# A change to a kernel

A Trainium2 kernel in raw Bass. Each change is traced through the code before it is run; then its result is given, and at the end why.

## The inputs

From the reference program:

~~~python
D_MODEL = 1024
BATCH = 1
SEQ = 512
DEPTH = 1
DEC_BATCH = 1
DEC_SEQ = 32
PAST_LEN = 512
CHUNK = 64
HEAD_DIM = 64
A_HEADS = 8
A_KV = 2
A_GROUP = A_HEADS // A_KV
WINDOW = 128
WIN_CHUNKS = WINDOW // CHUNK
BAND = (WIN_CHUNKS + 1) * CHUNK
B_HEADS = 8
B_KV = 2
B_GROUP = B_HEADS // B_KV
IDX_HEADS = 8
IDX_DIM = 64
TOPK_MAX = 256
Q_BLOCK = 128
N_BUCKETS = 32
MAX_DIST = 128
PLE_DIM = 256
N_GROUPS = 4
EXP_PER_GROUP = 8
N_EXPERTS = N_GROUPS * EXP_PER_GROUP
TOP_K_IN_GROUP = 2
D_EXPERT = 512
MOE_BLOCK = 128
EPS = 1e-6
ATTN_SCALE = HEAD_DIM ** -0.5
IDX_SCALE = IDX_DIM ** -0.5
IDX_HEAD_SCALE = IDX_HEADS ** -0.5
A_Q_W = A_HEADS * HEAD_DIM
A_KV_W = A_KV * HEAD_DIM
B_Q_W = B_HEADS * HEAD_DIM
B_KV_W = B_KV * HEAD_DIM
IDX_Q_W = IDX_HEADS * IDX_DIM
IN_WIDTHS = (A_Q_W, A_KV_W, A_KV_W, B_Q_W, B_KV_W, B_KV_W, IDX_Q_W, IDX_DIM, IDX_HEADS, D_MODEL, D_MODEL)
IN_SPLITS = tuple(int(v) for v in np.cumsum(IN_WIDTHS)[:-1])
IN_W = int(sum(IN_WIDTHS))
~~~

The reference program's inputs, by name, type and shape:

~~~text
x_prompt: float32 [1, 512, 1024]
x_sample: float32 [1, 32, 1024]
cache_win_k: float32 [1, 1, 128, 2, 64]
cache_win_v: float32 [1, 1, 128, 2, 64]
cache_k: float32 [1, 1, 512, 2, 64]
cache_v: float32 [1, 1, 512, 2, 64]
cache_idx_k: float32 [1, 1, 512, 64]
p_prompt: float32 [1, 1, 512, 256]
p_sample: float32 [1, 1, 32, 256]
rel_bias: float32 [32, 16]
g_attn: float32 [1, 1024]
w_in: float32 [1, 1024, 4168]
attn_sink: float32 [1, 8]
w_branch_a: float32 [1, 512, 1024]
w_branch_b: float32 [1, 512, 1024]
w_out: float32 [1, 1024, 1024]
g_ffn: float32 [1, 1024]
w_group: float32 [1, 1024, 4]
b_group: float32 [1, 4]
w_router: float32 [1, 1024, 32]
b_router: float32 [1, 32]
w_up: float32 [1, 32, 1024, 512]
w_gate: float32 [1, 32, 1024, 512]
w_down: float32 [1, 32, 512, 1024]
g_ple: float32 [1, 1024]
w_ple_gate: float32 [1, 1024, 1024]
w_ple: float32 [1, 256, 1024]
g_final: float32 [1024]
~~~

## The kernel

This version passes the check below. Parts that the changes do not touch are left out, as marked.

~~~python
from contextlib import ExitStack
import math
import numpy as np
import concourse.bass as bass
from concourse import mybir
F32 = mybir.dt.float32
BF16 = mybir.dt.bfloat16
F32R = mybir.dt.float32r
I32 = mybir.dt.int32
U32 = mybir.dt.uint32
ALU = mybir.AluOpType
ACT = mybir.ActivationFunctionType
AX = mybir.AxisListType.X
P = 128
D = 1024
KD = D // P
NP = 512
NS = 32
NT = NP + NS
HALF = NT // 2
TILES = 5
ROWS = [P, P, P, P, NS]
PAD = TILES * P
PAST = 512
CHUNK = 64
HD = 64
HEADS = 8
KV = 2
HG = HEADS // KV
# ... lines 30 to 35 left out
TW = 256
# ... lines 37 to 40 left out
QW = 256
CHUNKS = 2 * D // QW
EPS = 1e-6
BIG = -1e37
# ... lines 45 to 59 left out
C_QA, C_KVA, C_QB, C_KVB, C_IQ, C_IK, C_GA, C_GB = 0, 512, 768, 1280, 1536, 2048, 2120, 3144
# ... lines 61 to 84 left out
        self.slot, self.fill, self.by, self.out, self.before = slot, fill, by, out, before
# ... lines 86 to 89 left out
        before = (order[n - slots].by, order[n - slots].out) if n >= slots else None
# ... lines 91 to 95 left out
WIDE, WIDE_DONE = ring(
# ... lines 97 to 101 left out
NARROW, NARROW_DONE = ring(
    [('table', 'dve')] + [(('ikw', t), 'dve') for t in range(TILES)]
    + [(('kvb', t), 'act') for t in range(TILES)] + [(('kva', t), 'act') for t in range(TILES)], 2)
UNITS, GROUP_OF, GROUP_UNITS, SET_OF, SET_LAST = [], [], [], [], []
# ... lines 106 to 134 left out
def _program(nc, A, ctx):
    free_from = [(nc.sbuf_base + 31) // 32 * 32]
    twins = {}
    def twin(v, stage, lo, hi):
        t = nc.alloc_sbuf_tensor_at(name=f"{v.name}_{stage}_{lo}", shape=[P, hi - lo], dtype=F32R,
                                    offset=address[v.name] + 4 * lo)
        twins.setdefault((v.name, stage), []).append((lo, hi, t))
# ... lines 142 to 147 left out
    def rounded(v, stage="merge"):
        at = v.offset - v.offset // v.ap[0][0] * v.ap[0][0]
        for lo, hi, t in twins[(v.tensor.name, stage)]:
            if lo <= at < hi:
                return bass.AP(tensor=t, offset=v.offset // v.ap[0][0] * (hi - lo) + at - lo,
                               ap=[[hi - lo, v.ap[0][1]]] + [list(x) for x in v.ap[1:]])
    def sem(name):
        return ctx.enter_context(nc.semaphore(name))
    x_nat = sb("x_nat", [P, TILES, D])
    hT = sb("hT", [P, KD, PAD])
    xf = sb("xf", [P, TILES, D])
# ... lines 159 to 161 left out
    before = sb("before", [P, P], BF16)
# ... lines 163 to 167 left out
    sink_in = sb("sink_in", [P, HEADS])
    stat = sb("stat", [P, 4, 10, HEADS])
    wts = sb("wts", [P, TILES, 2])
    slot_i = sb("slot_i", [P, TILES, 2], U32)
    over_i = sb("over_i", [1, OVER + 1], I32)
    arena = sb("arena", [P, 35700])
    assert free_from[0] <= nc.sbuf_usable_end
    for v in (hT, xf):
        for stage in ("merge", "gate"):
# ... lines 177 to 182 stand in the diff
        n = int(np.prod(dims)) * (2 if dt == BF16 else 4) // 4
        lo = int(kb * 256)
        assert lo + n <= 35700
        v = arena[:, lo:lo + n]
        v = v.bitcast(dt) if dt != F32 else v
        names = "abcd"[:len(dims)]
        if len(dims) == 1:
            return v
        return v.rearrange(f"p ({' '.join(names)}) -> p {' '.join(names)}",
                           **{k: d for k, d in zip(names[1:], dims[1:])})
    slab = [at(0, [KD, 512]), at(16, [KD, 512])]
    slab_ikw = at(16, [KD, IKW])
    slab_kvb = at(24, [KD, 256])
    slab_kva = at(16, [KD, 256])
    toep = at(32.5, [3, 16, TW], BF16)
# ... lines 198 to 200 left out
    ikT = at(68.5, [NP + PAST + NS])
    msk = at(73, [P + 256 + 384 + 512 + PAST + NS], BF16)
    MSK = {0: (0, P), 1: (P, 256), 2: (P + 256, 384), 3: (P + 640, 512), 's': (P + 1152, PAST + NS)}
    qx = at(80, [HEADS, NT])
    qb = at(97.5, [HEADS, NT])
    score = at(115, [4, PAST + NS])
    rl = at(124, [3, PAST + NS])
    pT_sb = [at(115 + 8 * k, [KV, 4, 2, P]) for k in range(2)]
    pT_s = [at(115 + 8 * k, [KV, 5, P]) for k in range(2)]
    pr = [at(131 + 2.125 * k, [PAST + NS]) for k in range(3)]
    zero = at(135, [D])
    tab = at(124, [DIST])
    tab2 = at(125.5, [DIST])
    tabp = at(127, [3, DIST], BF16)
    onehot = at(115, [DIST])
# ... lines 216 to 221 stand in the diff
    ik_n = kv[:, 2560:3200].rearrange("p (t n) -> p t n", t=TILES)
    iw_n = kv[:, 3200:3240].rearrange("p (t n) -> p t n", t=TILES)
    ca_k, ca_v = kv[:, 3240:3368], kv[:, 3368:3496]
    cb_k = kv[:, 3496:4008].rearrange("p (t n) -> p t n", t=4)
    cb_v = kv[:, 4008:4520].rearrange("p (t n) -> p t n", t=4)
    ci_k = kv[:, 4520:5032].rearrange("p (t r n) -> p t r n", t=4, r=2)
    xff = xf[:, :, :].rearrange("p t n -> p (t n)")
    oT = [xff[:, 0:4 * NT].rearrange("p (h n) -> p h n", h=4), xff[:, 4 * NT:8 * NT].rearrange("p (h n) -> p h n", h=4)]
# ... lines 230 to 233 left out
    hT_hi = at(80, [KD, NT])
    oT_hi = [at(24, [4, NT]), at(97.5, [4, NT])]
    mT = at(56.5, [KD, NT])
    mT_hi = [oT_hi[0][:, m, :] for m in range(4)] + [at(88.25, [4, NT])[:, m, :] for m in range(4)]
    sg = [at(74, [NT]), at(76.25, [NT])]
# ... lines 239 to 260 left out
    hb = hT[:, :, :].rearrange("p c t -> p (c t)")
# ... lines 262 to 277 left out
    pT = at(80, [2, NT])
    x3n = [at(84.5, [D]), at(88.5, [D])]
    h3_hi = [at(128, [KD, P]), at(132, [KD, P])]
    ps = ctx.enter_context(nc.psum_tensor("ps", [P, 8, 512], F32))
    def wide(slot):
        return ps[:, 2 * slot:2 * slot + 2, :].rearrange("p b n -> p (b n)")
    def by_half(v):
        return v.rearrange("p (a n) -> p a n", a=2)
    def banks(w, lo=0, hi=P):
        return w[lo:hi].rearrange("p (a n) -> p a n", a=2)[:, :, 0:HALF]
    ys = nc.dram_tensor("expert_rows", [SLOTS, D], F32, kind="Internal").ap()
    toep_d = nc.dram_tensor("toeplitz", [3, 16, P, DIST], BF16, kind="Internal").ap()
    x_in = [sem(f"x_in{t}") for t in range(TILES)]
    consts_in = sem("consts_in")
    table_in = sem("table_in")
    slab_in = {n: sem(f"slab_in_{n}") for n in ['iq', 'ikw', 'kvb', 'qb', 'kva', 'qa']}
# ... lines 294 to 300 stand in the diff
    dve_step, act_step, pool_step = sem("dve_step"), sem("act_step"), sem("pool_step")
    nrm_set, squares, rstd_ready = sem("nrm_set"), sem("squares"), sem("rstd_ready")
    xn_ready = {"dve": sem("xn_ready_dve"), "act": sem("xn_ready_act")}
    tabp_ready = sem("tabp_ready")
    relu_ready, relu_used = sem("relu_ready"), sem("relu_used")
    masks_ready, toep_ready = sem("masks_ready"), sem("toep_ready")
# ... lines 307 to 337 left out
    w_in = A['w_in'][0].rearrange("(p c) n -> p c n", c=KD)
    def tok(t):
        return slice(t * P, t * P + ROWS[t])
    block = ctx.enter_context(nc.Block())
    @block.sync
    def _(sp):
        def load(dst, src, s):
            sp.dma_start(dst, src).then_inc(s, 16)
# ... lines 346 to 348 left out
        for n, g in enumerate(['g_attn', 'g_ffn', 'g_ple']):
# ... lines 350 to 352 left out
        load(slab[0], w_in[:, :, C_IQ:C_IQ + 512], slab_in['iq'])
        load(slab_ikw, w_in[:, :, C_IK:C_IK + IKW], slab_in['ikw'])
        load(slab_kvb, w_in[:, :, C_KVB:C_KVB + 256], slab_in['kvb'])
        sp.wait_ge(tabp_ready, 1)
        for r in range(3):
            load(toep_d[r], tabp[0:16, r, :].unsqueeze(1).to_broadcast([16, P, DIST]), toep_out)
        for by, count in NORMS[-2:]:
            sp.wait_ge(xn_ready[by], count)
        load(ca_k, A['cache_win_k'][0, 0].rearrange("s k d -> s (k d)"), cache_in)
        load(ca_v, A['cache_win_v'][0, 0].rearrange("s k d -> s (k d)"), cache_in)
        load(cb_k, A['cache_k'][0, 0].rearrange("(t s) k d -> s t (k d)", s=P), cache_in)
        load(cb_v, A['cache_v'][0, 0].rearrange("(t s) k d -> s t (k d)", s=P), cache_in)
        for r in range(2):
# ... lines 366 to 371 stand in the diff
        for hh in range(HG):
            for r in range(3):
# ... lines 374 to 383 stand in the diff
            for g in range(KV):
                load(c_br[k][g * HD:(g + 1) * HD], A[('w_branch_a', 'w_branch_b')[q // 4]][0].rearrange(
                    "(g h d) n -> g d h n", g=KV, h=HG)[g][:, :, col:col + QW], chunk_in[k])
        sp.wait_ge(wide_full, WIDE[('qa', 3)].fill)
        load_chunk(0)
        sp.wait_ge(ot_out, len(GROUP_UNITS))
        load_chunk(1)
        sp.wait_ge(rows_zeroed, 16 * ZEROINGS)
        for k in range(4):
            load(w_o[k], A['w_out'][0].rearrange("(c p) n -> p c n", p=P)[:, :, k * QW:(k + 1) * QW], w_o_in)
        sp.wait_ge(kv_stored, 16 * 10)
        load(x_nat[:, 0:4, :], A['x_prompt'][0].rearrange("(t p) n -> p t n", p=P), x_again)
        load(x_nat[0:NS, 4, :], A['x_sample'][0], x_again)
        for q in range(2, CHUNKS):
            sp.wait_ge(late_full, LATE[('b' + 'ab'[(q - 2) // 4], (q - 2) % 4 * 2 + 1)].fill)
# ... lines 399 to 404 left out
        sp.wait_ge(late_full, LATE[('out', 4)].fill)
        for e in range(PLACES):
            load_gu(e, e)
            if e == 2:
                sp.wait_ge(late_full, LATE['logits'].fill)
            load_dn(e, e)
        def next_expert(k, e):
            sp.wait_ge(gu_done, e - (PLACES - 1))
            load_gu(k, e)
            sp.wait_ge(dn_done, e - (PLACES - 1))
            load_dn(k, e)
        with sp.Fori(0, BODIES - 1) as i:
# ... lines 417 to 420 left out
        sp.wait_ge(gu_done, EXPERTS - PLACES + 1)
        sp.wait_ge(ye_stored[1], 32 * PAIRS)
        load(w_pg, A['w_ple_gate'][0].rearrange("(p c) n -> p c n", c=KD), w_pg_in)
        sp.wait_ge(dn_done, EXPERTS)
        n_over = sp.value_load(over_i[0:1, OVER:OVER + 1], min_val=0, max_val=OVER)
        with sp.If(n_over > 0):
            with sp.Fori(0, n_over) as k:
                sp.wait_ge(ov['stored'], k * 32 + 32)
                e = sp.value_load(over_i[0:1, bass.ds(k, 1)], min_val=0, max_val=EXPERTS - 1)
# ... lines 430 to 432 left out
        sp.wait_ge(ov['stored'], n_over * 32 + 32)
        for s in range(2):
            sp.wait_ge(ye_stored[s], 32 + 32 * PAIRS)
# ... lines 436 to 438 left out
        for t in range(TILES):
            sp.wait_ge(yo_ready, t + 1)
            dst = A['y_prompt'][0, t * P:(t + 1) * P, :] if t < 4 else A['y_sample'][0]
            sp.dma_start(dst, yo[t][0:ROWS[t], :]).then_inc(y_stored[t % 2], 16)
        sp.wait_ge(y_stored[0], 48)
        sp.wait_ge(y_stored[1], 32)
    @block.gpsimd
    def _(pool):
        n = [0]
        def link(ins):
            n[0] += 1
            ins.then_inc(pool_step, 1)
            pool.wait_ge(pool_step, n[0])
        link(pool.memset(ident[:, :], 0.0))
        link(pool.affine_select(out=ident[:, :], in_=ident[:, :], compare_op=ALU.not_equal, fill=1.0, base=0,
                                pattern=[[-1, P]], channel_multiplier=1))
        link(pool.memset(onesb[:, :], 1.0))
        link(pool.tensor_copy(identb[:, :], ident[:, :]))
        link(pool.affine_select(out=before[:, :], in_=onesb[:, :], compare_op=ALU.is_gt, fill=0.0, base=0,
                                pattern=[[1, P]], channel_multiplier=-1))
        pool.memset(hT[:, :, NT:PAD], 0.0)
# ... lines 460 to 467 stand in the diff
            pool.dma_start(ys[bass.ds(i * P, P), :], zero).then_inc(rows_zeroed, 16)
        pool.dma_start(ys[SLOTS // P * P:SLOTS, :], zero[0:SLOTS % P, :]).then_inc(rows_zeroed, 16)
        def store(dst, src):
            pool.dma_start(dst, src).then_inc(kv_stored, 16)
# ... lines 472 to 477 stand in the diff
            store(A[nm + '_sample'][0, 0].rearrange("s k d -> s (k d)"), kv_b[0:NS, 4, c:c + P])
        pool.wait_ge(narrow_out['act'], NARROW[('kva', 4)].out)
# ... lines 480 to 487 stand in the diff
        for k in range(8):
            pool.wait_ge(o_high, k + 1)
            low(oT[k // 4][:, k % 4, :], oT_hi[k // 4][:, k % 4, :]).then_inc(o_split, 1)
        pool.wait_ge(rows_zeroed, 16 * ZEROINGS)
# ... lines 492 to 496 left out
        for t in range(TILES):
            for k in range(2):
                pool.indirect_dma_start(yg[0:ROWS[t], t, k, :], None, ys, bass.IndirectOffsetOnAxis(
                    ap=slot_i[0:ROWS[t], t, k:k + 1], axis=0)).then_inc(gathered[t], 16)
        for t in range(TILES - 1):
            r = ROWS[t]
            pool.wait_ge(last_out['act'], LAST[('gate', t)].out)
            link(pool.tensor_tensor(sgl[t][0:r, :], sgl[t][0:r, :], xf[0:r, t, :], ALU.mult))
            pool.tensor_tensor(x_nat[0:r, t, :], x_nat[0:r, t, :], sgl[t][0:r, :], ALU.add).then_inc(x4_ready, 1)
    @block.tensor
    def _(pe):
        def open_slot(plan, name, out):
            u = plan[name]
            if u.before:
                pe.wait_ge(out[u.before[0]], u.before[1])
            return u.slot
        def project(slot, lhs, n_lhs, s_in, col):
            w = wide(slot)
            for c in range(KD):
# ... lines 516 to 530 stand in the diff
                mm = pe.matmul(dst[0:ROWS[t], 0:n], hT[:, c, tok(t)], s[:, c, 0:n], start=c == 0, stop=c == KD - 1)
            return mm
        pe.wait_ge(consts_ready, 1)
        for t in range(TILES):
            w = wide(open_slot(WIDE, ('xT', t), wide_out)).rearrange("p (c t) -> p c t", c=KD)
            pe.wait_ge(xn_ready[NORMS[t][0]], NORMS[t][1])
            r = ROWS[t]
            for c in range(KD):
                mm = pe.transpose(w[:, c, 0:r], xf[0:r, t, c:D:KD], ident[0:r, 0:r])
            mm.then_inc(wide_full, 1)
        pe.wait_ge(table_in, 32)
        open_slot(NARROW, 'table', narrow_out)
        pe.matmul(ps[0:16, 6, 0:DIST], relb[0:BUCKETS, :], onehot[0:BUCKETS, :], start=True, stop=True)\
            .then_inc(narrow_full, 1)
        pe.wait_ge(slab_in['iq'], 16)
        pe.wait_ge(wide_out['dve'], WIDE[('xT', 4)].out)
        for m in range(4):
            slot = open_slot(WIDE, ('iq', m), wide_out)
            project(slot, lambda c: slab[0][:, c, m * P:(m + 1) * P], P, None, 0).then_inc(wide_full, 1)
        pe.wait_ge(slab_in['ikw'], 16)
        for t in range(TILES):
            slot = open_slot(NARROW, ('ikw', t), narrow_out)
            by_token(ps[:, 6 + slot, :], slab_ikw, IKW, t).then_inc(narrow_full, 1)
        w = wide(open_slot(WIDE, ('ikT', 'p'), wide_out))
        pe.wait_ge(narrow_out['dve'], NARROW[('ikw', 4)].out)
        for t in range(4):
            mm = pe.transpose(w[:, t * P:(t + 1) * P], ik_n[:, t, :], ident[:, :])
        mm.then_inc(wide_full, 1)
        w = wide(open_slot(WIDE, ('ikT', 's'), wide_out))
# ... lines 560 to 562 left out
        pe.transpose(w[:, PAST:PAST + NS], ik_n[0:NS, 4, :], ident[0:NS, 0:NS]).then_inc(wide_full, 1)
        pe.wait_ge(wide_out['act'], WIDE[('iq', 3)].out)
        pe.wait_ge(wide_out['dve'], WIDE[('ikT', 's')].out)
        for b in BLOCKS:
            for h in range(HEADS):
                w = wide(open_slot(WIDE, ('dots', b, h), wide_out))
                if b == 's':
                    pe.matmul(w[0:NS, 0:PAST], qx[:, h, NP:NT], ikT[:, NP:NP + PAST], start=True, stop=True)
                    mm = pe.matmul(w[0:NS, PAST:PAST + NS], qx[:, h, NP:NT], ikT[:, NP + PAST:NP + PAST + NS],
                                   start=True, stop=True)
# ... lines 573 to 583 stand in the diff
                mm = pe.transpose(w[:, t * P:(t + 1) * P], kv_n[:, t, 0:P], ident[:, :])
            mm.then_inc(wide_full, 1)
            w = wide(open_slot(WIDE, ('k' + br + 'T', 's'), wide_out))
            past = PAST if br == 'b' else WIN
# ... lines 588 to 597 stand in the diff
        def scores(u):
            br, b, j = UNITS[u]
            if u >= 2:
# ... lines 601 to 606 stand in the diff
            n = unit_keys(br, b)
            q, kT = (qx, kaT) if br == 'a' else (qb, kbT)
            for lo in range(0, n, 512):
                hi = min(n, lo + 512)
                if b == 's':
                    for hh in range(HG):
                        pe.matmul(w[32 * hh:32 * hh + NS, lo:hi], q[:, 2 * hh + j, NP:NT], kT[:, NP + lo:NP + hi],
                                  start=True, stop=False)
                else:
                    k0 = P * (b + 1) - n
                    pe.matmul(w[:, lo:hi], q[:, j, tok(b)], kT[:, k0 + lo:k0 + hi], start=True, stop=False)
            wb = WIN + NS if b == 's' else min(n, TW)
            for r in range(3):
                if b == 's':
                    tp = toep_s[:, r, 2 * (br == 'b') + j, :]
                else:
                    hd = HEADS * (br == 'b') + (j % 2) * HG + j // 2
                    tp = toep[:, r, hd, TW - wb:TW]
                cuts = sorted({n - wb, n} | {c for c in (512,) if n - wb < c < n})
                for lo, hi in zip(cuts, cuts[1:]):
                    mm = pe.matmul(w[:, lo:hi], identb[:, :], tp[:, lo - (n - wb):hi - (n - wb)], start=False,
                                   stop=br == 'a' and r == 2)
            if br == 'b':
                m0, _ = MSK[b]
                for lo in range(0, n, 512):
                    hi = min(n, lo + 512)
                    mm = pe.matmul(w[:, lo:hi], identb[:, :], msk[:, m0 + lo:m0 + hi], start=False, stop=True)
# ... lines 634 to 687 left out
        for q in range(CHUNKS):
            k, n = q % 2, q // 4
            br = 'ab'[n]
            for j in range(2):
# ... lines 692 to 695 left out
                three(w, c_gate_hi[k], c_gate[k], cols, hT_hi, hT, KD).then_inc(late_full, 1)
# ... lines 697 to 722 left out
        def out_rows_sample():
            w = wide(open_slot(LATE, ('out', 4), late_out))
            quarters(w, mT_s, lambda q: (w_o_hi[q], w_o[q]), "merge").then_inc(late_full, 1)
        def logits_turned(part, lo, hi):
            w = wide(open_slot(LATE, ('lgT', part), late_out))
            pe.wait_ge(late_out['dve'], LATE[('hT', hi // P - 1)].out)
# ... lines 729 to 834 left out
        def project_p(t):
            w = wide(open_slot(LAST, ('pp', t), last_out))
            for q in range(4):
                dst = w[:, q * QW:(q + 1) * QW] if t < TILES - 1 else w[32 * q:32 * q + NS, 0:QW]
# ... lines 839 to 879 left out
    def _(act):
        def close(plan, name, full):
            u = plan[name]
            act.wait_ge(full, u.fill)
            return u.slot
        act.sem_inc(ye_free, 2)
        for s in range(2):
            act.sem_inc(ye_stored[s], 32)
        act.sem_inc(ov['stored'], 32)
        def load(dst, src, s):
            act.dma_start(dst, src).then_inc(s, 16)
# ... lines 891 to 895 left out
        load(sink_in[:, :], A['attn_sink'].to_broadcast([P, HEADS]), consts_in)
        act.wait_ge(nrm_set, 1)
        for t in (0, 1, 2, 4):
            act.wait_ge(x_in[t], 16)
            r = ROWS[t]
            act.activation(xf[0:r, t, :], x_nat[0:r, t, :], ACT.Square, accum_out=nrm[0:r, t:t + 1]).then_inc(squares, 1)
        act.wait_ge(rstd_ready, 1)
# ... lines 903 to 914 stand in the diff
            for h in range(HEADS):
                w = wide(close(WIDE, ('dots', b, h), wide_full))
                if n >= 3:
                    act.wait_ge(relu_used, n - 2)
# ... lines 919 to 924 stand in the diff
                slot = NARROW[('kv' + br, t)].slot
                act.wait_ge(narrow_full, NARROW[('kv' + br, t)].fill)
                act.activation(kv_n[0:ROWS[t], t, :], ps[0:ROWS[t], 6 + slot, 0:256], ACT.Copy)\
                    .then_inc(narrow_out['act'], 1)
            w = wide(close(WIDE, ('k' + br + 'T', 'p'), wide_full))
# ... lines 930 to 940 stand in the diff
            g, keys = GROUP_OF[u], unit_keys(br, b)
            act.wait_ge(max_ready, u + 1)
            if u >= 3:
                act.wait_ge(pt_full, u - 2)
            act.activation(pr[u % 3][:, 0:keys], wide(u % 2)[:, 0:keys], ACT.Exp, bias=stat[:, 0, g, j:j + 1],
                           accum_out=stat[:, 1, g, j:j + 1]).then_inc(exp_done, 1)
            if br == 'a':
                c = HEADS + j if b == 's' else j
                act.activation(stat[:, 2, g, j:j + 1], sinks[:, c:c + 1], ACT.Exp,
# ... lines 950 to 955 stand in the diff
                high(oT_hi[0][:, k - KD, :], oT[0][:, k - KD, :]).then_inc(o_high, 1)
        def chunk_highs(q):
            k = q % 2
            act.wait_ge(chunk_in[k], 48 * (q // 2 + 1))
            high(c_gate_hi[k], c_gate[k]).then_inc(chunk_high, 1)
            high(c_br_hi[k], c_br[k]).then_inc(chunk_high, 1)
        def gate(q, j):
            n = 2 * q + j
            w = wide(close(LATE, ('g' + 'ab'[q // 4], n % KD), late_full))
            if n >= 2:
                act.wait_ge(late_out['dve'], LATE[('b' + 'ab'[(n - 2) // KD], (n - 2) % KD)].out)
            act.activation(by_half(sg[n % 2]), banks(w), ACT.Sigmoid).then_inc(late_out['act'], 1)
        def merged_high(m):
            act.wait_ge(late_out['dve'], LATE[('bb', m)].out)
            high(mT_hi[m], mT[:, m, :])
            act.activation(mT_s[:, m, :], mT[:, m, NP:NT], ACT.Copy).then_inc(m_high, 1)
        def w_out_high(k):
            high(w_o_hi[k], w_o[k]).then_inc(w_o_high, 1)
        chunk_highs(0)
        act.wait_ge(ot_out, len(GROUP_UNITS))
        for q in range(CHUNKS):
# ... lines 977 to 979 left out
            else:
                act.wait_ge(w_o_in, 64)
                act.wait_ge(late_full, LATE[('bb', 5)].fill)
                for k in range(3):
                    w_out_high(k)
            if q in (1, 2):
                for k in (2 * q - 2, 2 * q - 1):
                    high(oT_hi[1][:, k, :], oT[1][:, k, :]).then_inc(o_high, 1)
# ... lines 988 to 1005 left out
        def pair(i, j):
            p = i * BODY + j
            for s in range(2):
                act.wait_ge(gu_done, p * 2 + (s + 1))
                act.activation(hid[s], ps[:, 2 + s, 0:256], ACT.Silu).then_inc(sil_done, 1)
            for s in range(2):
                act.wait_ge(dn_done, p * 2 + (s + 1))
                act.wait_ge(ye_stored[s], p * 32 + 32)
                act.activation(ye[s], ps[:, 6 + s, :], ACT.Copy).then_inc(ye_free, 1)
# ... lines 1015 to 1021 left out
        for q in range(4):
            cols = slice(q * QW, (q + 1) * QW)
            high(w_pg_hi[:, :, cols], w_pg[:, :, cols], "gate").then_inc(w_pg_high, 1)
        n_over = act.value_load(over_i[0:1, OVER:OVER + 1], min_val=0, max_val=OVER)
        with act.If(n_over > 0):
            with act.Fori(0, n_over) as k:
                act.wait_ge(ov['gu_done'], k + 1)
                act.activation(hid[0], ps[:, 2, 0:256], ACT.Silu).then_inc(ov['sil_done'], 1)
                act.wait_ge(ov['dn_done'], k + 1)
                act.wait_ge(ye_stored[0], 32 + 32 * PAIRS)
                act.activation(ye[0], ps[:, 6, :], ACT.Copy).then_inc(ov['ye_ready'], 1)
# ... lines 1033 to 1035 left out
        for half, (lo, cols) in enumerate(((0, NP), (NP, NS))):
            w = wide(close(LAST, ('pT', half), last_full)).rearrange("p (c t) -> p c t", c=2)
            act.activation(pT[:, :, lo:lo + cols], w[:, :, 0:cols], ACT.Copy).then_inc(last_out['act'], 1)
        def project_p(t):
            w = wide(close(LAST, ('pp', t), last_full))
            if t < TILES - 1:
                ins = act.activation(xf[:, t, :], w, ACT.Copy)
            else:
                for q in range(4):
                    ins = act.activation(xf[0:NS, t, q * QW:(q + 1) * QW], w[32 * q:32 * q + NS, 0:QW], ACT.Copy)
            ins.then_inc(last_out['act'], 1)
        def squares_of(t, ready, dst, col, done):
            n = ROWS[t]
            act.wait_ge(ready, t + 1)
            act.activation(dst[0:n, :], x_nat[0:n, t, :], ACT.Square, accum_out=nrm[0:n, col:col + 1]).then_inc(done, 1)
        def third_squares(t):
            if t >= 2:
                act.wait_ge(last_full, LAST[('h3T', t - 2)].fill)
# ... lines 1054 to 1059 left out
        def third_high(t):
# ... lines 1061 to 1063 left out
            if t >= 2:
                act.wait_ge(last_full, LAST[('gate', t - 2)].fill)
            high(h3_hi[t % 2], hT[:, :, tok(t)], "gate").then_inc(h3_high, 1)
# ... lines 1067 to 1076 left out
        for t in range(TILES):
# ... lines 1078 to 1083 left out
            if t < TILES - 1:
                ins = act.activation(sgl[t], w, ACT.Sigmoid)
            else:
                for q in range(4):
                    ins = act.activation(sgl[t][0:NS, q * QW:(q + 1) * QW], w[32 * q:32 * q + NS, 0:QW], ACT.Sigmoid)
            ins.then_inc(last_out['act'], 1)
# ... lines 1090 to 1096 left out
    def _(dve):
        n = [0]
        def link(ins):
            n[0] += 1
            ins.then_inc(dve_step, 1)
            dve.wait_ge(dve_step, n[0])
        def close(plan, name, full):
            u = plan[name]
            dve.wait_ge(full, u.fill)
            return u.slot
        def rstd(r, col, done=None, n=1):
# ... lines 1108 to 1111 left out
            for k in range(3):
# ... lines 1113 to 1118 left out
                ins = dve.tensor_tensor(y if k < 2 else v, y, z, ALU.mult)
                if k == 2 and done is not None:
                    ins.then_inc(done, 1)
# ... lines 1122 to 1134 left out
        for t in (1, 3):
            dve.tensor_scalar(xf[:, t, :], x_nat[:, t, :], nrm[:, t:t + 1], None, ALU.mult).then_inc(xn_ready['dve'], 1)
        dve.wait_ge(consts_in, 16 * CONSTS)
        for t in range(TILES):
            turned(wide(close(WIDE, ('xT', t), wide_full)), ROWS[t], t, 0).then_inc(wide_out['dve'], 1)
        dve.wait_ge(consts_ready, 1)
        close(NARROW, 'table', narrow_full)
        dve.tensor_copy(tab[0:16, :], ps[0:16, 6, 0:DIST]).then_inc(narrow_out['dve'], 1)
        dve.wait_ge(narrow_out['dve'], NARROW['table'].out)
        link(dve.tensor_tensor(nrm[0:16, 31:32], tab[0:16, 0:1], nrm[0:16, 30:31], ALU.mult))
        link(dve.tensor_scalar(tab[0:16, :], tab[0:16, :], nrm[0:16, 31:32], None, ALU.subtract))
        for r in range(3):
            ins = dve.tensor_copy(tabp[0:16, r, :], tab[0:16, :])
            if r == 2:
                ins.then_inc(tabp_ready, 1)
# ... lines 1150 to 1152 left out
            link(dve.tensor_tensor(tab[0:16, :], tab[0:16, :], tab2[0:16, :], ALU.subtract))
        dve.memset(msk, 0.0)
        for t in range(TILES):
            r = ROWS[t]
            slot = close(NARROW, ('ikw', t), narrow_full)
            src = ps[0:r, 6 + slot, :]
            dve.tensor_copy(ik_n[0:r, t, :].rearrange("p (a n) -> p a n", a=2),
                            src[:, 0:HD].unsqueeze(1).to_broadcast([r, 2, HD]))
            dve.tensor_scalar(iw_n[0:r, t, :], src[:, HD:IKW], IW_SCALE, None, ALU.mult).then_inc(narrow_out['dve'], 1)
        w = wide(close(WIDE, ('ikT', 'p'), wide_full))
        dve.tensor_copy(ikT[:, 0:NP], w[:, 0:NP]).then_inc(wide_out['dve'], 1)
        w = wide(close(WIDE, ('ikT', 's'), wide_full))
        dve.tensor_copy(ikT[:, NP:NP + PAST + NS], w[:, 0:PAST + NS]).then_inc(wide_out['dve'], 1)
        dve.wait_ge(narrow_out['dve'], NARROW_DONE['dve'])
        k = 0
        for s, b in enumerate(BLOCKS):
            rows, keys, t = (NS, PAST + NS, 4) if b == 's' else (P, P * (b + 1), b)
            sc = score[0:rows, s, 0:keys]
            for h in range(HEADS):
                dve.wait_ge(wide_out['act'], WIDE[('dots', b, h)].out)
# ... lines 1173 to 1175 left out
                else:
                    dve.scalar_tensor_tensor(sc, a, wt, sc, ALU.mult, ALU.add).then_inc(relu_used, 1)
                k += 1
                dve.wait_ge(relu_used, k)
            if b != 's':
                link(dve.memset(score[0:CHUNK, s, keys - CHUNK:keys], OUT))
        dve.tensor_copy(sinks[:, 0:HEADS].rearrange("p (h g) -> p h g", g=KV),
                        sink_in[:, :].rearrange("p (g h) -> p h g", g=KV))
        for hh in range(HG):
            dve.tensor_copy(sinks[32 * hh:32 * hh + NS, HEADS:HEADS + KV], sink_in[32 * hh:32 * hh + NS, hh:HEADS:HG])
# ... lines 1186 to 1194 stand in the diff
            rows, keys = (NS, PAST + NS) if b == 's' else (P, P * (b + 1))
            sc = score[0:rows, s, 0:keys]
            for it in range((TOPK_S if b == 's' else TOPK_P) // 8):
                link(dve.max(top[0:rows], sc))
                link(dve.match_replace(sc, top[0:rows], sc, TAKEN))
            m0, _ = MSK[b]
            if b != 's':
                dve.tensor_scalar(msk[:, m0:m0 + keys], sc, TAKEN, BIG, ALU.not_equal, ALU.mult).then_inc(masks_ready, 1)
            else:
                for hh in range(HG):
# ... lines 1205 to 1210 stand in the diff
            dve.wait_ge(s_full, u + 1)
            ins = dve.tensor_reduce(stat[:, 0, g, j:j + 1], wide(u % 2)[:, 0:keys], AX, ALU.max, negate=True)
            ins.then_inc(rowmax_step if br == 'a' else max_ready, 1)
        def max_with_sink(u):
            br, b, j = UNITS[u]
            if br == 'a':
                c, nm = HEADS + j if b == 's' else j, stat[:, 0, GROUP_OF[u], j:j + 1]
                dve.wait_ge(rowmax_step, u + 1)
                dve.tensor_tensor(nm, nm, nsinks[:, c:c + 1], ALU.min).then_inc(max_ready, 1)
        def copy_turned(u):
# ... lines 1221 to 1223 left out
            w = ps[:, 4:6, :].rearrange("p b n -> p (b n)")
# ... lines 1225 to 1228 left out
            k2, src = SET_OF[u] % 2, w[:, off:off + full].rearrange("p (k n) -> p k n", n=P)
            if b != 's':
                ins = dve.tensor_copy(pT_sb[k2][:, j % 2, 0:full // P, j // 2 % 2, :], src)
            else:
                dve.tensor_copy(pT_s[k2][:, j, 0:full // P, :], src)
                ins = dve.tensor_copy(pT_s[k2][0:rest, j, full // P, :], w[0:rest, off + full:off + full + P])
            ins.then_inc(pt_out, 1)
        def sum_with_sink(u):
            br, b, j = UNITS[u]
            tot, snk = (stat[:, q, GROUP_OF[u], j:j + 1] for q in (1, 2))
            if br == 'a':
                dve.wait_ge(sink_done, u + 1)
                dve.tensor_tensor(tot, tot, snk, ALU.add).then_inc(sum_step, 1)
# ... lines 1242 to 1254 left out
        def copy_outputs(g):
            br, b, _ = UNITS[GROUP_UNITS[g][0]]
            o = oT[br == 'b']
            dve.wait_ge(pv_done, SET_OF[GROUP_UNITS[g][-1]] + 1)
            if b == 's':
                dve.tensor_copy(o[:, :, NP:NT], ps[:, 6 + g % 2, 0:P].rearrange("p (h n) -> p h n", h=HG))\
                    .then_inc(ot_out, 1)
# ... lines 1262 to 1267 stand in the diff
            if 1 <= u <= len(UNITS):
                sum_with_sink(u - 1)
            if u + 1 < len(UNITS):
                row_max(u + 1)
# ... lines 1272 to 1281 left out
        def low(v, hi, stage="merge"):
            return dve.tensor_tensor(rounded(v, stage), v, rounded(hi, stage).bitcast(F32), ALU.subtract)
        def chunk_lows(q):
            k = q % 2
            for part, (v, hi) in enumerate(((c_gate[k], c_gate_hi[k]), (c_br[k], c_br_hi[k]))):
                dve.wait_ge(chunk_high, 2 * q + part + 1)
                low(v, hi).then_inc(chunk_split, 1)
        def merge(q, j):
            br, m = 'ab'[q // 4], (2 * q + j) % KD
            v = sg[m % 2]
            w = wide(close(LATE, ('b' + br, m), late_full))
            dve.wait_ge(late_out['act'], LATE[('g' + br, m)].out)
            if br == 'a':
                dve.tensor_tensor(by_half(mT[:, m, :]), by_half(v), banks(w), ALU.mult).then_inc(late_out['dve'], 1)
            else:
                link(dve.tensor_tensor(by_half(v), by_half(v), banks(w), ALU.mult))
                dve.tensor_tensor(mT[:, m, :], mT[:, m, :], v, ALU.add).then_inc(late_out['dve'], 1)
        def merged_low(m):
            dve.wait_ge(m_high, m + 1)
            low(mT[:, m, :], mT_hi[m]).then_inc(m_split, 1)
        def w_out_low(k):
            dve.wait_ge(w_o_high, k + 1)
            low(w_o[k], w_o_hi[k]).then_inc(w_o_split, 1)
# ... lines 1305 to 1324 left out
        def residual(t):
            r = ROWS[t]
            w = wide(close(LATE, ('out', t), late_full))
            if t < TILES - 1:
                dve.tensor_tensor(x_nat[:, t, :], x_nat[:, t, :], w, ALU.add).then_inc(late_out['dve'], 1)
            else:
                for q in range(4):
                    ins = dve.tensor_copy(xf[0:NS, t, q * QW:(q + 1) * QW], w[32 * q:32 * q + NS, 0:QW])
# ... lines 1333 to 1339 left out
            dve.tensor_scalar(xf[0:r, t, :], x_nat[0:r, t, :], v, None, ALU.mult).then_inc(xf_ready, 1)
        residual(0)
        for t in range(TILES):
# ... lines 1343 to 1350 left out
            turned(wide(close(LATE, ('hT', t), late_full)), ROWS[t], t, 1).then_inc(late_out['dve'], 1)
# ... lines 1352 to 1358 left out
        for k in range(OVER):
            ins = dve.memset(rt_step[:, k:k + 1], float(k))
# ... lines 1361 to 1369 left out
        dve.tensor_tensor(lg, w[:, 0:TILES * nl].rearrange("p (t n) -> p t n", t=TILES),
                          b_rt[:, :].unsqueeze(1).to_broadcast([P, TILES, nl]), ALU.add).then_inc(late_out['dve'], 1)
# ... lines 1372 to 1381 left out
        dve.tensor_tensor(rt_ge, lg[:, :, 0:GROUPS], bc(rt_gm, GROUPS), ALU.subtract).then_inc(rt_exp_in, 1)
# ... lines 1383 to 1390 left out
        dve.tensor_tensor(rt_e21, rt_gm, rt_m1, ALU.subtract).then_inc(rt_exp_in, 1)
# ... lines 1392 to 1429 left out
        def pick_twice(n, step):
            for t in range(TILES):
                ins = dve.tensor_scalar(pick[:, t, 0:n], iota[:, 0:n], slot_f[:, t, 0:1], None, ALU.is_equal)
            if step is None:
                link(ins)
            else:
                ins.then_inc(pick_step, 1)
                dve.wait_ge(pick_step, step)
            for t in range(TILES):
                ins = dve.scalar_tensor_tensor(pick[:, t, 0:n], iota[:, 0:n], slot_f[:, t, 1:2], pick[:, t, 0:n],
# ... lines 1440 to 1497 left out
        def add_experts(t):
# ... lines 1499 to 1502 left out
            dve.scalar_tensor_tensor(x, yg[0:r, t, 1, :], wts[0:r, t, 1:2], x, ALU.mult, ALU.add).then_inc(x3_ready, 1)
# ... lines 1504 to 1506 left out
        def third_low(t):
            if t < TILES - 1:
                dve.wait_ge(h3_high, t + 1)
                low(hT[:, :, tok(t)], h3_hi[t % 2], "gate").then_inc(h3_split, 1)
        def gate_weights_low(q):
            cols = slice(q * QW, (q + 1) * QW)
            dve.wait_ge(w_pg_high, q + 1)
            low(w_pg[:, :, cols], w_pg_hi[:, :, cols], "gate").then_inc(w_pg_split, 1)
        def finish(t):
            r = ROWS[t]
            if t == TILES - 1:
                dve.wait_ge(last_out['act'], LAST[('gate', t)].out)
                link(dve.tensor_tensor(sgl[t][0:r, :], sgl[t][0:r, :], xf[0:r, t, :], ALU.mult))
                dve.tensor_tensor(x_nat[0:r, t, :], x_nat[0:r, t, :], sgl[t][0:r, :], ALU.add).then_inc(x4_last, 1)
# ... lines 1521 to 1524 left out
        def turn_third(t):
            turned(wide(close(LAST, ('h3T', t), last_full)), ROWS[t], t, 2).then_inc(last_out['dve'], 1)
# ... lines 1527 to 1545 left out
def kernel(**inputs):
# ... lines 1547 to 1550 left out
    for name in INPUTS:
        a = np.ascontiguousarray(inputs[name])
        arrays[f"in_{name}"] = a
        A[name] = nc.dram_tensor(f"in_{name}", a.shape, mybir.dt.from_np(a.dtype), kind="ExternalInput").ap()
    a = bucket_columns()
    arrays["in_bucket_of_distance"] = a
    A['bucket_of_distance'] = nc.dram_tensor("in_bucket_of_distance", a.shape, F32, kind="ExternalInput").ap()
    for name, shape in OUTPUTS:
        A[name] = nc.dram_tensor(f"out_{name}", shape, F32, kind="ExternalOutput").ap()
# ... lines 1560 to 1562 left out
~~~

## The check

Each version is built for the chip and then run in the instruction-level simulator with its race detector on. The run must end, and the outputs must be finite and agree with the reference within bounds. A version can fail by a data race, a semaphore race, a deadlock, NaN or inf, wrong values, a read of memory that it has not written, or a refusal by the build. The simulator fills memory that was never written with NaN and refuses most reads of bytes that still belong to an earlier tile.

## Change 1, to the kernel above

~~~diff
--- before.py
+++ after.py
@@ -177,6 +177,8 @@
             twin(v, stage, 0, 5 * D)
     for lo, hi in ((0, 24), (24, 32.5), (32.5, 56.5), (56.5, 73.5), (80, 97), (97.5, 106), (106.25, 114.25), (115, 139)):
         twin(arena, "merge", int(lo * 256), int(hi * 256))
+    for lo, hi in ((0, 16), (16, 24), (24, 32), (32.5, 40.5), (40.5, 48.5), (80, 97.5), (97.5, 115)):
+        twin(arena, "front", int(lo * 256), int(hi * 256))
     for lo, hi in ((48, 80), (96, 128), (128, 136)):
         twin(arena, "gate", lo * 256, hi * 256)
     def at(kb, dims, dt=F32):
@@ -216,6 +218,12 @@
     relb = at(117, [16])
     sinks = at(139, [HEADS + 2])
     nsinks = at(139.1, [HEADS + 2])
+    hT_f = xf[:, :, :].rearrange("p t n -> p (t n)")[:, 0:KD * NT].rearrange("p (c n) -> p c n", c=KD)
+    kv_hi = {'b': at(32.5, [KD, 256]), 'a': at(40.5, [KD, 256])}
+    def plane(h):
+        return 2 * (h % HG) + h // HG
+    def q_hi(dst, m, k):
+        return dst[:, plane(2 * m + k), 0:512].rearrange("p (c n) -> p c n", c=4)
     kv = x_nat[:, :, :].rearrange("p t n -> p (t n)")
     kv_a = kv[:, 0:1280].rearrange("p (t n) -> p t n", t=TILES)
     kv_b = kv[:, 1280:2560].rearrange("p (t n) -> p t n", t=TILES)
@@ -294,7 +302,9 @@
     cache_in = sem("cache_in")
     toep_out, toep_in = sem("toep_out"), sem("toep_in")
     consts_ready = sem("consts_ready")
-    q_zeroed = sem("q_zeroed")
+    q_zeroed, q_clean = sem("q_zeroed"), sem("q_clean")
+    f_high, f_split, f_restored, sw_high, sw_split = (sem(n) for n in
+        ["f_high", "f_split", "f_restored", "sw_high", "sw_split"])
     zero_ready, rows_zeroed = sem("zero_ready"), sem("rows_zeroed")
     wide_full, wide_out = sem("wide_full"), {'dve': sem("wide_out_dve"), 'act': sem("wide_out_act")}
     narrow_full, narrow_out = sem("narrow_full"), {'dve': sem("narrow_out_dve"), 'act': sem("narrow_out_act")}
@@ -366,6 +376,10 @@
             load(ci_k[:, :, r, :], A['cache_idx_k'][0, 0].rearrange("(t s) d -> s t d", s=P), cache_in)
         sp.wait_ge(wide_full, WIDE[('iq', 3)].fill)
         load(slab[0], w_in[:, :, C_QB:C_QB + 512], slab_in['qb'])
+        sp.wait_ge(wide_full, WIDE[('ikT', 'p')].fill)
+        load(slab_kva, w_in[:, :, C_KVA:C_KVA + 256], slab_in['kva'])
+        sp.wait_ge(narrow_full, NARROW[('kva', 4)].fill)
+        load(slab[1], w_in[:, :, C_QA:C_QA + 512], slab_in['qa'])
         sp.wait_ge(toep_out, 48)
         load(toep, bass.AP(tensor=toep_d.tensor, offset=toep_d[0].offset + P,
                            ap=[[DIST - 1, P], [16 * P * DIST, 3], [P * DIST, 16], [1, TW]]), toep_in)
@@ -374,10 +388,6 @@
                 load(toep_s[32 * hh:32 * hh + NS, r],
                      bass.AP(tensor=toep_d.tensor, offset=toep_d[0].offset + (16 * r + hh) * P * DIST + P,
                              ap=[[DIST - 1, NS], [HG * P * DIST, 4], [1, WIN + NS]]), toep_in)
-        sp.wait_ge(wide_full, WIDE[('ikT', 'p')].fill)
-        load(slab_kva, w_in[:, :, C_KVA:C_KVA + 256], slab_in['kva'])
-        sp.wait_ge(narrow_full, NARROW[('kva', 4)].fill)
-        load(slab[1], w_in[:, :, C_QA:C_QA + 512], slab_in['qa'])
         def load_chunk(q):
             k, col = q % 2, q % 4 * QW
             load(c_gate[k], w_in[:, :, (C_GA, C_GB)[q // 4] + col:(C_GA, C_GB)[q // 4] + col + QW], chunk_in[k])
@@ -460,8 +470,7 @@
         link(pool.memset(nrm[:, 30:31], 1.0))
         pool.affine_select(out=nrm[:, 30:31], in_=nrm[:, 30:31], compare_op=ALU.is_ge, fill=0.0, base=-HEADS,
                            pattern=[[0, 1]], channel_multiplier=1).then_inc(consts_ready, 1)
-        pool.memset(qx, 0.0)
-        pool.memset(qb, 0.0).then_inc(q_zeroed, 1)
+        pool.memset(qx, 0.0).then_inc(q_zeroed, 1)
         pool.memset(zero, 0.0).then_inc(zero_ready, 1)
         pool.wait_ge(zero_ready, 1)
         with pool.Fori(MAIN // P, SLOTS // P) as i:
@@ -472,6 +481,21 @@
         pool.wait_ge(narrow_out['dve'], NARROW[('ikw', 4)].out)
         store(A['new_idx_k_prompt'][0, 0].rearrange("(t s) d -> s t d", s=P), ik_n[:, 0:4, 0:HD])
         store(A['new_idx_k_sample'][0, 0], ik_n[0:NS, 4, 0:HD])
+        def low(v, hi, stage="merge"):
+            return pool.tensor_tensor(rounded(v, stage), v, rounded(hi, stage).bitcast(F32), ALU.subtract)
+        pool.wait_ge(narrow_full, NARROW[('ikw', 4)].fill)
+        for c in range(KD):
+            pool.wait_ge(f_high, c + 1)
+            low(hT[:, c, 0:NT], hT_f[:, c, :]).then_inc(f_split, 1)
+        for part, (v, br) in enumerate(((slab_kvb, 'b'), (slab_kva, 'a'))):
+            pool.wait_ge(sw_high, part + 1)
+            low(v, kv_hi[br], "front").then_inc(sw_split, 1)
+        def query_weights_low(first, s, dst):
+            for m in range(4):
+                pool.wait_ge(sw_high, first + m)
+                low(s[:, 0:4, m * P:(m + 1) * P], q_hi(dst, m, 0), "front")
+                low(s[:, 4:8, m * P:(m + 1) * P], q_hi(dst, m, 1), "front").then_inc(sw_split, 1)
+        query_weights_low(3, slab[0], qb)
         pool.wait_ge(narrow_out['act'], NARROW[('kvb', 4)].out)
         for nm, c in (('new_k', 0), ('new_v', P)):
             store(A[nm + '_prompt'][0, 0].rearrange("(t s) k d -> s t (k d)", s=P), kv_b[:, 0:4, c:c + P])
@@ -480,8 +504,17 @@
         for nm, c in (('new_win_k', 0), ('new_win_v', P)):
             store(A[nm + '_prompt'][0, 0].rearrange("s k d -> s (k d)"), kv_a[:, 3, c:c + P])
             store(A[nm + '_sample'][0, 0].rearrange("s k d -> s (k d)"), kv_a[0:NS, 4, c:c + P])
-        def low(v, hi):
-            return pool.tensor_tensor(rounded(v), v, rounded(hi).bitcast(F32), ALU.subtract)
+        query_weights_low(7, slab[1], qx)
+        for q, dst in (('qb', qb), ('qa', qx)):
+            for m in range(4):
+                pool.wait_ge(wide_full, WIDE[(q, m)].fill)
+                for h in (2 * m, 2 * m + 1):
+                    lo = (1 - h // HG) * HD
+                    ins = pool.memset(dst[lo:lo + HD, plane(h), :], 0.0)
+        ins.then_inc(q_clean, 1)
+        for c in range(KD):
+            pool.tensor_tensor(hT[:, c, 0:NT], rounded(hT[:, c, 0:NT]).bitcast(F32), rounded(hT_f[:, c, :]).bitcast(F32),
+                               ALU.add).then_inc(f_restored, 1)
         for c in range(KD):
             pool.wait_ge(h_high, c + 1)
             low(hT[:, c, 0:NT], hT_hi[:, c, :]).then_inc(h_split, 1)
@@ -516,15 +549,6 @@
                 for a in range(2):
                     mm = pe.matmul(w[:, a * 512:a * 512 + HALF], lhs(c), hT[:, c, a * HALF:(a + 1) * HALF],
                                    start=c == 0, stop=c == KD - 1)
-            return mm
-        def project_pair(slot, s, hh):
-            w = wide(slot)
-            for c in range(KD):
-                for a in range(2):
-                    for g in range(KV):
-                        mm = pe.matmul(w[g * HD:(g + 1) * HD, a * 512:a * 512 + HALF],
-                                       s[:, c, (g * HG + hh) * HD:(g * HG + hh + 1) * HD],
-                                       hT[:, c, a * HALF:(a + 1) * HALF], start=c == 0, stop=c == KD - 1)
             return mm
         def by_token(dst, s, n, t):
             for c in range(KD):
@@ -573,11 +597,16 @@
                 else:
                     mm = pe.matmul(w[:, 0:P * (b + 1)], qx[:, h, tok(b)], ikT[:, 0:P * (b + 1)], start=True, stop=True)
                 mm.then_inc(wide_full, 1)
+        pe.wait_ge(f_split, KD)
         for br, s, c_k, kv_n in (('b', slab_kvb, cb_k, kv_b), ('a', slab_kva, None, kv_a)):
-            pe.wait_ge(slab_in['kv' + br], 16)
+            pe.wait_ge(sw_split, 'ba'.index(br) + 1)
             for t in range(TILES):
                 slot = open_slot(NARROW, ('kv' + br, t), narrow_out)
-                by_token(ps[:, 6 + slot, :], s, 256, t).then_inc(narrow_full, 1)
+                for c in range(KD):
+                    for k, (st, mv) in enumerate(((hT_f, kv_hi[br]), (hT_f, s), (hT, kv_hi[br]))):
+                        mm = pe.matmul(ps[0:ROWS[t], 6 + slot, 0:256], rounded(st[:, c, tok(t)]),
+                                       rounded(mv[:, c, :], "front"), start=c == 0 and k == 0, stop=c == KD - 1 and k == 2)
+                mm.then_inc(narrow_full, 1)
             w = wide(open_slot(WIDE, ('k' + br + 'T', 'p'), wide_out))
             pe.wait_ge(narrow_out['act'], NARROW[('kv' + br, 4)].out)
             for t in range(4):
@@ -588,10 +617,18 @@
             for t in range(past // P):
                 pe.transpose(w[:, t * P:(t + 1) * P], cb_k[:, t, :] if br == 'b' else ca_k, ident[:, :])
             pe.transpose(w[:, past:past + NS], kv_n[0:NS, 4, 0:P], ident[0:NS, 0:NS]).then_inc(wide_full, 1)
-        for q, s in (('qb', slab[0]), ('qa', slab[1])):
-            pe.wait_ge(slab_in[q], 16)
+        for n, (q, s, dst) in enumerate((('qb', slab[0], qb), ('qa', slab[1], qx))):
             for m in range(4):
-                project_pair(open_slot(WIDE, (q, m), wide_out), s, m).then_inc(wide_full, 1)
+                w = wide(open_slot(WIDE, (q, m), wide_out))
+                pe.wait_ge(sw_split, 3 + 4 * n + m)
+                for c in range(KD):
+                    hi, lo = q_hi(dst, m, c // 4)[:, c % 4, :], s[:, c, m * P:(m + 1) * P]
+                    for k, (st, mv) in enumerate(((hi, hT_f), (hi, hT), (lo, hT_f))):
+                        for a in range(2):
+                            mm = pe.matmul(w[:, a * 512:a * 512 + HALF], rounded(st, "front"),
+                                           rounded(mv[:, c, a * HALF:(a + 1) * HALF]), start=c == 0 and k == 0,
+                                           stop=c == KD - 1 and k == 2)
+                mm.then_inc(wide_full, 1)
         for by in ('dve', 'act'):
             pe.wait_ge(wide_out[by], WIDE_DONE[by])
             pe.wait_ge(narrow_out[by], NARROW_DONE[by])
@@ -601,6 +638,7 @@
                 pe.wait_ge(exp_done, u - 1)
             if u == 0:
                 pe.wait_ge(toep_ready, 1)
+                pe.wait_ge(q_clean, 1)
             if br == 'b' and j == 0:
                 pe.wait_ge(masks_ready, [0, 1, 2, 3, 's'].index(b) + 1)
             w = wide(u % 2)
@@ -903,12 +941,23 @@
         for t in (0, 2, 4):
             r = ROWS[t]
             act.activation(xf[0:r, t, :], x_nat[0:r, t, :], ACT.Copy, scale=nrm[0:r, t:t + 1]).then_inc(xn_ready['act'], 1)
+        def high(dst, src, stage="merge"):
+            return act.activation(rounded(dst, stage), src, ACT.Copy)
+        act.wait_ge(wide_out['dve'], WIDE[('xT', 4)].out)
+        for c in range(KD):
+            high(hT_f[:, c, :], hT[:, c, 0:NT]).then_inc(f_high, 1)
         act.wait_ge(q_zeroed, 1)
         def halves(dst, w, m, scale):
             act.activation(by_half(dst[0:HD, 2 * m, :]), banks(w, 0, HD), ACT.Copy, scale=scale)
             return act.activation(by_half(dst[HD:P, 2 * m + 1, :]), banks(w, HD, P), ACT.Copy, scale=scale)
         for m in range(4):
             halves(qx, wide(close(WIDE, ('iq', m), wide_full)), m, 1.0).then_inc(wide_out['act'], 1)
+        act.wait_ge(slab_in['kvb'], 16)
+        high(kv_hi['b'], slab_kvb, "front").then_inc(sw_high, 1)
+        def query_weights_high(s, dst):
+            for m in range(4):
+                high(q_hi(dst, m, 0), s[:, 0:4, m * P:(m + 1) * P], "front")
+                high(q_hi(dst, m, 1), s[:, 4:8, m * P:(m + 1) * P], "front").then_inc(sw_high, 1)
         act.wait_ge(toep_out, 48)
         n = 0
         for b in BLOCKS:
@@ -919,6 +968,12 @@
                 rows, keys = (NS, PAST + NS) if b == 's' else (P, P * (b + 1))
                 act.activation(rl[0:rows, n % 3, 0:keys], w[0:rows, 0:keys], ACT.Relu).then_inc(wide_out['act'], 1)
                 n += 1
+            if b == 1:
+                act.wait_ge(slab_in['kva'], 16)
+                high(kv_hi['a'], slab_kva, "front").then_inc(sw_high, 1)
+            if b == 2:
+                act.wait_ge(slab_in['qb'], 16)
+                query_weights_high(slab[0], qb)
         for br, dst, past in (('b', kbT, PAST), ('a', kaT, WIN)):
             kv_n = kv_b if br == 'b' else kv_a
             for t in range(TILES):
@@ -930,11 +985,17 @@
             act.activation(dst[:, 0:NP], w[:, 0:NP], ACT.Copy).then_inc(wide_out['act'], 1)
             w = wide(close(WIDE, ('k' + br + 'T', 's'), wide_full))
             act.activation(dst[:, NP:NP + past + NS], w[:, 0:past + NS], ACT.Copy).then_inc(wide_out['act'], 1)
+        act.wait_ge(slab_in['qa'], 16)
+        query_weights_high(slab[1], qx)
         for q, dst in (('qb', qb), ('qa', qx)):
             for m in range(4):
-                halves(dst, wide(close(WIDE, (q, m), wide_full)), m, HD ** -0.5).then_inc(wide_out['act'], 1)
-        def high(dst, src, stage="merge"):
-            return act.activation(rounded(dst, stage), src, ACT.Copy)
+                w = wide(close(WIDE, (q, m), wide_full))
+                for s in range(2):
+                    h = 2 * m + s
+                    g = h // HG
+                    ins = act.activation(by_half(dst[g * HD:(g + 1) * HD, plane(h), :]), banks(w, s * HD, (s + 1) * HD),
+                                         ACT.Copy, scale=HD ** -0.5)
+                ins.then_inc(wide_out['act'], 1)
         act.wait_ge(consts_in, 16 * CONSTS)
         act.wait_ge(rows_zeroed, 16 * ZEROINGS)
         for u, (br, b, j) in enumerate(UNITS):
@@ -950,6 +1011,7 @@
                                bias=stat[:, 0, g, j:j + 1]).then_inc(sink_done, 1)
             k, odd = divmod(u - UNITS_A, 2)
             if odd == 1 and 0 <= k < KD:
+                act.wait_ge(f_restored, KD)
                 high(hT_hi[:, k, :], hT[:, k, 0:NT]).then_inc(h_high, 1)
             if odd == 1 and KD <= k < KD + 4:
                 act.wait_ge(ot_out, len(GROUP_UNITS) // 2)
@@ -1186,9 +1248,6 @@
         link(dve.memset(nsinks, 0.0))
         link(dve.tensor_scalar(nsinks, sinks, -1.0, None, ALU.mult))
         link(dve.memset(msk[0:CHUNK, CHUNK:P], BIG))
-        dve.wait_ge(toep_in, 16 * 13)
-        dve.memset(toep[0:CHUNK, 0, 0:HEADS, TW - CHUNK:TW], BIG)
-        dve.memset(toep[CHUNK:P, 0, 0:HEADS, 0:CHUNK], BIG).then_inc(toep_ready, 1)
         dve.sem_inc(masks_ready, 1)
         top = nrm[:, 16:24]
         for s, b in enumerate(BLOCKS):
@@ -1205,6 +1264,9 @@
                     ins = dve.tensor_scalar(msk[32 * hh:32 * hh + NS, m0:m0 + keys], sc, TAKEN, BIG, ALU.not_equal,
                                             ALU.mult)
                 ins.then_inc(masks_ready, 1)
+        dve.wait_ge(toep_in, 16 * 13)
+        dve.memset(toep[0:CHUNK, 0, 0:HEADS, TW - CHUNK:TW], BIG)
+        dve.memset(toep[CHUNK:P, 0, 0:HEADS, 0:CHUNK], BIG).then_inc(toep_ready, 1)
         def row_max(u):
             br, b, j = UNITS[u]
             g, keys = GROUP_OF[u], unit_keys(br, b)
@@ -1262,6 +1324,7 @@
             else:
                 dve.tensor_copy(o[:, :, tok(b)], ps[:, 6 + g % 2, :].rearrange("p (h n) -> p h n", h=HG))\
                     .then_inc(ot_out, 1)
+        dve.wait_ge(f_restored, KD)
         row_max(0)
         max_with_sink(0)
         for u in range(len(UNITS) + 4):
~~~

### Trace

1. The hunks, in order.
- New float32r twins of `arena`, stage "front": 0–16, 16–24, 24–32, 32.5–40.5, 40.5–48.5, 80–97.5, 97.5–115 KiB.
- New names: `hT_f` (in `xf`), `kv_hi` at 32.5 and 40.5 KiB, `plane`, `q_hi` (planes of `qb`/`qx` as scratch).
- New semaphores `q_clean`, `f_high`, `f_split`, `f_restored`, `sw_high`, `sw_split`.
- SP: the `kva` and `qa` loads move ahead of the `toep` load.
- Pool: the `qb` memset goes. Low parts are written in place into `hT` and the slabs, query half-planes are zeroed later, and `hT` is restored.
- PE: `project_pair` goes. The kv and q projections become three float32r matmuls, with waits on `f_split`, `sw_split`, `q_clean`.
- ACT: high copies, a new query evacuation, a wait on `f_restored`.
- DVE: the `toep` memsets move after the masks, and a wait on `f_restored` is added.

2. `kv_hi` against `toep`. `toep` is 3·16·256·2 = 24576 bytes, so 32.5–56.5 KiB, which covers both `kv_hi` tiles. Does the `toep` load land on live weights? SP runs `sp.wait_ge(narrow_full, NARROW[('kva', 4)].fill)` before it. That count comes from the last matmul reading `kv_hi['a']`, and the b matmuls precede it on PE. The load follows every read.

3. Does the SP reorder close a cycle? The `kva` load needs the `('ikT','p')` fill, which PE gives before the dots. ACT waits `slab_in['kva']` after block 1. `toep_out` is incremented by earlier SP loads, so ACT's `toep_out >= 48` is met without the moved wait. DVE's `toep_in` wait now sits after the masks, so the mask loop is not held. The `BLOCKS` list is left out. `score` has 4 rows and one mask is given by `sem_inc`; the hooks need blocks 1 and 2 in that order. No cycle shows.

4. Counts on `sw_high`/`sw_split`. ACT gives 1 (kvb), 2 (kva), 3–6 (qb, m=0..3), 7–10 (qa). Pool waits 1, 2, then `first + m` = 3..6 and 7..10. PE waits 1, 2, then `3 + 4 * n + m` = 3..6 and 7..10. The three series agree. `f_high`, `f_split` and `f_restored` each count to 8 from one engine.

5. `hT_f` over `xf`, and `hT` split in place. `hT_f` holds 8·544 = 4352 of 5120 words. ACT waits `wide_out['dve']` for `('xT', 4)`, which follows PE's transposes of `xf` and DVE's writes of `hT`. Pool overwrites `hT` after the `('ikw', 4)` fill, and PE issued the `iq` matmuls earlier; the Trainium skill (TensorE: Matmul & The Clock Gate) states matmuls finish in program order. ACT's read of chunk c is covered by `f_high >= c + 1`. The restore follows Pool's wait on the `('qa', 3)` fill. `oT` shares `xf`, and `dve.wait_ge(f_restored, KD)` holds `copy_outputs` back. Ordered throughout.

6. Slab bytes. `slab_kva` at 16–24 KiB overwrites `slab_ikw` after the `ikT` fill, as before. `slab[1]` (16–32) loads after the `('kva', 4)` fill, which follows Pool's lows through `sw_split`. `rounded(slab[1][:, 4:8, ...], "front")` starts at 16 + 8 = 24 KiB, inside the twin 24–32, and chunks 0–3 end below 24. For `slab_kvb`, at = 24 KiB falls in the third twin. The `tok(4)` slice of `hT_f` is 512..544, in range.

7. `q_hi` planes. `plane(h)` for h = 0..7 gives 0, 2, 4, 6, 1, 3, 5, 7. So m=0 uses planes 0 and 2, m=1 uses 4 and 6, m=2 uses 1 and 3, m=3 uses 5 and 7, all distinct. Output m holds heads 2m and 2m+1, and lands in the very planes that held its weights, after its own fill. `scores` reads plane j as head `(j % 2) * HG + j // 2`, which inverts `plane`. ACT writes `qx` scratch only after the dots, since it has closed every dots fill. The layout is right.

8. Partition shift in the evacuation. For m=0, s=1: h=1, g=0, source partitions 64–127, destination 0–63. The printed `project_p` copy reads `w[32 * q:32 * q + NS]` into `xf[0:NS]` on the same engine, so a shifted ACT copy is in use; both starts here are quadrant boundaries. Pool's memset covers `lo = (1 - h // HG) * HD`, the other 64 partitions, so Pool and ACT writes are disjoint. All 544 columns of each plane get written on both halves, so dropping the first `qb` memset leaves nothing unwritten for `scores`. PE waits `q_clean` and `WIDE_DONE`.

9. PSUM groups. In the q projection `start` is set for c=0, k=0 on both a=0 and a=1, which are separate banks of the wide slot; 272 columns each. The kv group uses one bank with one start. No two groups share a bank.

10. Neighbours on one engine. On ACT, `halves` writes `qx` for `iq`, and much later `query_weights_high(slab[1], qx)` rewrites it, with ACT waits on fills in between that descend from those writes. The high copy then the evacuation to the same plane are chained by `sw_high`, `sw_split`, `wide_full`. On Pool, the paired `low` calls touch disjoint chunks, and only the second increments; likewise only the last memset increments `q_clean`. This leans on earlier Pool instructions being finished when the later one completes; each core runs its share in order and completion needs all eight cores. The restore writes `hT[:, c]` after Pool's own low, chained by `f_split` and the `wide_full` wait. The later `low(hT, hT_hi)` waits `h_high`, which follows `f_restored`. On DVE the second `toep` memset increments for both, disjoint regions on a FIFO queue.

11. `kv_hi` first write against earlier users of 32.5–48.5 KiB. The printed early tiles sit at 115 and above; lines 198–200 are left out. `q_hi(qb)` at 97.5–115 ends exactly where `score` begins: 8·544·4 = 17408 bytes = 17 KiB, ending at 114.5.

12. Names. The restore writes `hT` under its fp32 name from float32r views, and ACT then reads it under that name. Pool writes the slab lows under the twin name and PE reads them under the same "front" twin. `hT_f` is written and read under the "merge" twin of `xf`. Planes written under the twin are fully rewritten under `qb`/`qx` before `scores`. `toep` is written by DMA before use. Each read has a writer under its name.

13. Precision. High·high, high·low and low·high drop only low·low, and `hT` returns as low + high.

14. Weighing. No printed line shows a cycle, miscount or unordered access. The riskiest new access is the `toep` DMA over `kv_hi`, closed by SP's wait on the `('kva', 4)` fill. Next is the `xf` reuse, closed by `dve.wait_ge(f_restored, KD)`. A residual risk is a race involving left-out lines. The forecast is a pass.

Verdict before the run: it passes the check (chance of passing: 66 in 100).

### Result

The version failed with a data race.

~~~text
RaceCondition: Serialization hazard (Pool instruction with Q7 core 4 writing SBUF partitions 64-79 then Pool instruction with Q7 core 0 writing SBUF partitions 64-79): the earlier instruction is Pool instruction #61 and engine Pool is only synchronized with Pool instructions through #39 when the current instruction issues; two Q7 cores both reading, or both writing, the same 16 SBUF partitions at the same time can corrupt data and hang the Pool engine (seen on trn2 hardware). Make the Pool engine wait for the earlier instruction's completion before it issues the current one.
Earlier instruction:
I-456 :  PL TensorTensor out=[dt.float32r@arena_66_front_6144_81_set+384:[[2048, 128], [512, 4], [1, 128]]] in=[dt.float32@arena_66_set+6528:[[35700, 128], [512, 4], [1, 128]], dt.float32@arena_66_front_20480_84_set+3808:[[4480, 128], [1, 512]]] op=AluOpType.subtract  update:S[sw_split]++1
Current instruction:
I-458 :  PL Memset wait:S[wide_full]>=48 out=[dt.float32@arena_66_set+2309760:[[35700, 64], [1, 544]]] mode=Const constant=0 
~~~

## Trying a fix

The message pairs two writes. Pool #61 (I-456) is the last `low` of `query_weights_low(7, slab[1], qx)`: 128 partitions, so core 4 writes 64-79. I-458 is the added `pool.memset(dst[lo:lo + HD, plane(h), :], 0.0)` for `qb`, h=0, lo=64. Cores are counted from the operand's start, so core 0 writes 64-79. Its wait, `wide_full` at 48 for `('qb', 0)`, proves Pool complete only through #39, not #61. A repair must make Pool await its own lows: `sw_split` reaches 2 + 4 + 4 = 10 with #61. The reverse slip follows: memsets at lo=64, then the restore of `hT` on 128 partitions, with only `q_clean` marking the memsets' end. Among themselves the memsets agree: cores 0-3 always hold 64-127 or 0-63. Full-height memsets would overwrite evacuated heads.

~~~diff
--- before.py
+++ after.py
@@ -506,4 +506,5 @@
             store(A[nm + '_sample'][0, 0].rearrange("s k d -> s (k d)"), kv_a[0:NS, 4, c:c + P])
         query_weights_low(7, slab[1], qx)
+        pool.wait_ge(sw_split, 10)
         for q, dst in (('qb', qb), ('qa', qx)):
             for m in range(4):
@@ -513,4 +514,5 @@
                     ins = pool.memset(dst[lo:lo + HD, plane(h), :], 0.0)
         ins.then_inc(q_clean, 1)
+        pool.wait_ge(q_clean, 1)
         for c in range(KD):
             pool.tensor_tensor(hT[:, c, 0:NT], rounded(hT[:, c, 0:NT]).bitcast(F32), rounded(hT_f[:, c, :]).bitcast(F32),
~~~

Both changes between core mappings now have a completed Pool instruction behind them. Every one of the ten `sw_split` increments and the single `q_clean` increment is issued by Pool before its new wait, so neither wait can close a cycle or meet a later increment. The remaining risk is a second fault in what follows: the restore of `hT`, the shifted evacuation, or arena reuse through left-out lines. The printed orderings there look closed, so a pass is likelier than not. Chance of passing: 80 in 100.

The patched version passed the check.

The pass shows that the first added wait cures the reported pair by completion; no run tested the wait on `q_clean` alone, and the patched version was not run on a chip. Every part of the change stays. What is given up is overlap on Pool: the memsets start only after all lows of the query weights, and the restore only after all memsets. No other printed place shows the slip.

## Why change 1 failed

The rule that decides the case comes from the message: two Q7 cores must not both read, or both write, the same 16 partitions at once, even where, as here, the bytes are disjoint. The unchanged kernel's memsets of `qx` and `qb`, and its later 128-partition `low` calls, all started at partition 0, so each core kept the same partitions. By the message, such an overlap can corrupt data and hang the Pool engine, as seen on trn2.

The trace in hindsight. Step 10 went wrong. It examined the paired `low` calls and the memset chain, but not the boundary between the last `low` and the first memset, and leaned on "each core runs its share in order and completion needs all eight cores". Leaving that boundary without a wait assumed that both Pool instructions map the same partitions to the same cores. Step 8 had computed `lo = (1 - h // HG) * HD`, which is 64 for h=0, yet tested it only against ACT's writes. The wait between the two writes was printed as well: the `('qb', 0)` fill implies `sw_split >= 3`, not 10. The Trainium skill's warning (GPSIMD Engine Reference) that consecutive Pool instructions are no barrier between cores was reason to question it. Step 11 misstates an end: `qb` stops at 114.5 KiB; only its twin reaches 115. Its "The printed early tiles sit at 115 and above" is false too: the slabs, `ikT` and `qx` are printed below 115, though none of them covers 32.5–48.5 KiB. Step 14 repeats the error of step 10: "No printed line shows a cycle, miscount or unordered access" was false, since both instructions of the reported pair and the wait between them are printed. The patched version adds the missing wait at that boundary, and one at the boundary before the restore.

To carry over. When a change makes Pool compute instructions start at different partitions, find the groups of 16 partitions that two different cores would both read or both write. For each such pair, check that Pool waits for the earlier instruction's completion before it issues the later one, even where the bytes are disjoint.
